# A change to a kernel

A Trainium2 kernel in raw Bass. Each change is traced through the code before it is run; then its result is given, and at the end why.

## The inputs

From the reference program:

~~~python
D_MODEL = 1024
BATCH = 1
SEQ = 512
DEPTH = 1
N_MEM = 256
GDN_HEADS = 8
GDN_DK = 128
GDN_DV = 128
GDN_KW = GDN_HEADS * GDN_DK
GDN_VW = GDN_HEADS * GDN_DV
SHORT_CONV = 4
CHUNK = 64
CONV_CH = D_MODEL
CONV_WIDTH = 31
XATTN_HEADS = 4
XATTN_HD = D_MODEL // XATTN_HEADS
D_FF = 2816
QKV_W = 2 * GDN_KW + GDN_VW
IN_SIZES = (QKV_W, GDN_VW, GDN_HEADS, GDN_HEADS, 2 * CONV_CH, 2 * D_MODEL)
IN_WIDTH = QKV_W + GDN_VW + 2 * GDN_HEADS + 2 * CONV_CH + 2 * D_MODEL
DN_ALPHA = (2 * DEPTH) ** 0.25
DN_BETA = (8 * DEPTH) ** -0.25
LN_EPS = 1e-5
RMS_EPS = 1e-6
_first_inputs = first_inputs
_narrow_inputs = first_inputs
D_MIX = 2 * D_MODEL
SSD_WIDTH = D_MIX // 2
SSD_HEAD_DIM = 64
SSD_HEADS = SSD_WIDTH // SSD_HEAD_DIM
SSD_GROUPS = 2
SSD_HPG = SSD_HEADS // SSD_GROUPS
SSD_STATE = 128
SSD_CONV = 5
SSD_CHUNK = 64
XBC_WIDTH = SSD_WIDTH + 2 * SSD_GROUPS * SSD_STATE
HG_WIDTH = D_MIX - SSD_WIDTH
HG_EXPAND = 128
HG_HEADS = HG_WIDTH // HG_EXPAND
HG_DK = HG_EXPAND
def setup_inputs(seed=0):
    out = dict(first_inputs(seed))
    for name, value in second_inputs(seed + 1).items():
        if name != "x":
            out[name + "_2"] = value
    for name, value in third_inputs(seed + 2).items():
        if name != "x":
            out[name + "_3"] = value
    return out
def setup_inputs(seed=0):
    import zlib
    import numpy as np
    out = dict(_drawn_inputs(seed))
    spreads = {}
    factors = {'d_skip_2': 62.518, 'e_sgu_ln_b_3': 2.696}
    for name, (base, spread) in spreads.items():
        noise = np.random.default_rng([zlib.crc32(name.encode()), seed]).standard_normal(out[name].shape)
        drawn = base * np.exp(spread * noise) if base else spread * noise
        out[name] = __import__('jax').numpy.asarray(drawn.astype(out[name].dtype))
    for name, factor in factors.items():
        out[name] = (out[name] * factor).astype(out[name].dtype)
    return out
~~~

## The kernel

This version passes the check below. Parts that the changes do not touch are left out, as marked.

~~~python
import math
from contextlib import ExitStack
from itertools import zip_longest
import concourse.bass as bass
from concourse import mybir
F32 = mybir.dt.float32
U32 = mybir.dt.uint32
ALU = mybir.AluOpType
ACT = mybir.ActivationFunctionType
AX = mybir.AxisListType.X
MUL, ADD, SUB, MAX, MIN = ALU.mult, ALU.add, ALU.subtract, ALU.max, ALU.min
TOK = 512
NT = 4
D = 1024
# ... lines 15 to 20 stand in the diff
          ("b_conv_out", 8), ("ln2_g", 8), ("ln2_b", 8), ("ln3_g", 8), ("ln3_b", 8),
          ("ln4_g", 8), ("ln4_b", 8), ("ada_b_2", 48), ("norm_mix_w_2", 8), ("norm_mlp_w_2", 8),
          ("conv_w_2", 60), ("conv_b_2", 12), ("ssd_norm_w_2", 8), ("hg_lower_bounds_2", 16),
          ("hg_norm_w_2", 1), ("final_norm_w_2", 8), ("e_norm_g_3", 8), ("e_conv_w_3", 24),
          ("e_sgu_ln_g_3", 8), ("e_sgu_ln_b_3", 8), ("o_norm_g_3", 8), ("o_mu_3", 50),
# ... lines 26 to 37 left out
        self.dry, self.at, self.count = True, {}, {}
# ... lines 39 to 44 left out
        self.at[step] = (sem, self.count[sem.name])
        return sem
class Counting:
    def op(self, *args, **kwargs):
# ... lines 49 to 62 stand in the diff
        if name == "dve":
            self.pick, self.recip, self.scan = eng.copy_predicated, eng.reciprocal, eng.tensor_tensor_scan
            self.reduce = eng.tensor_reduce
    def wait_ge(self, sem, value):
        if sem is not None and self.seen.get(sem.name, 0) < value:
            self.seen[sem.name] = value
            self.e.wait_ge(sem, value)
    def inc(self, sem, *step):
        self.at.add(sem, 1, step)
        self.latest = self.at.at[step]
        return sem
    def also(self, *step):
        self.at.at[step] = self.latest
# ... lines 76 to 90 left out
        before = self.user.get(k)
# ... lines 92 to 100 left out
    def __init__(self, name, W, c0, nf, nk, X, ready, tok=False):
        self.name, self.W, self.c0, self.nf, self.nk, self.X, self.ready = name, W, c0, nf, nk, X, ready
# ... lines 103 to 112 left out
def staggered(gens, between=iter(()), n=0):
    active = []
    gens = list(gens)
    while gens or active:
        if gens:
            active.append(gens.pop(0))
        active = [g for g in active if next(g, True) is None]
        for _ in range(n):
            next(between, None)
def c3(a):
    return a.rearrange("p (c b) -> p c b", b=128)
def assemble(nc, ctx, io, out):
    at = Marks()
    def sb(name, shape):
        return ctx.enter_context(nc.sbuf_tensor(name, shape, F32))
    sem = {}
# ... lines 129 to 139 left out
    T = [sb(f"tmp{i}", [128, 516])[:, :] for i in range(8)]
    t512 = [t[:, 0:TOK] for t in T]
# ... lines 142 to 150 left out
    def const(name):
        i = CONSTS.index(name)
# ... lines 153 to 155 left out
    def prow(name):
        o = 0
        for n, k in ROWS:
            if n == name:
# ... lines 160 to 165 stand in the diff
        for q in ENGINES:
            if ("fence", q, *step) in at.at:
                e.wait_ge(*at("fence", q, *step))
# ... lines 169 to 173 left out
    def pe_pair(pe, g, j):
        s, m, n = sem["pe", "dense"], min(2, g.nf - j), g.X.ap.shape[2]
        into = [banks.take(g.name, j + f) for f in range(m)]
        for kg in range(0, g.nk, 8):
            kk = min(8, g.nk - kg)
# ... lines 179 to 181 left out
            for f in range(m):
# ... lines 183 to 185 left out
                for k in range(kk):
                    pe.wait_ge(*at(*g.ready, kg + k))
# ... lines 188 to 213 left out
    def pe_tok(pe, g, ncols):
        s = sem["pe", "dense"]
        for j in range(0, ncols, 256):
# ... lines 217 to 220 left out
            for t in range(g.X.ap.shape[2] // 128):
# ... lines 222 to 224 left out
                for k in range(g.nk):
                    pe.wait_ge(*at(*g.ready, k))
# ... lines 227 to 230 left out
    def sp_weights(sp):
        for (g, j, kg), slot, before in weights.order:
# ... lines 233 to 235 left out
            if before:
                sp.wait_ge(*at("w used", before[0].name, *before[1:]))
# ... lines 238 to 240 left out
            else:
                kk, m = min(8, g.nk - kg), min(2, g.nf - j)
# ... lines 243 to 248 left out
    def pe_sum(pe, name, aps, ready, lhsT=None):
        b, before = banks.take(*name)
        if before:
            pe.wait_ge(*at("out", *before))
        for k, a in enumerate(aps):
            pe.wait_ge(*at(*ready[k]))
            i = pe.mm(PS[b][:, 0:a.shape[1]], ones if lhsT is None else lhsT, a, start=k == 0, stop=k == len(aps) - 1)
        i.then_inc(pe.inc(sem["pe", "norm"], "mm", *name), 1)
    def pe_squares(pe, name, nt):
        b, before = banks.take("squares", name)
        if before:
            pe.wait_ge(*at("out", *before))
        for k in range(nt):
            pe.wait_ge(*at("square", name, k))
            pe.mm(PS[b], ones, t512[1 + k % 3], start=k == 0, stop=k == nt - 1).then_inc(
                pe.inc(sem["pe", "norm"], "mm", "squares", name, k), 1)
    def act_squares(a, name, X, ready, nt):
        for k in range(nt):
            a.wait_ge(*at(*ready, k))
# ... lines 268 to 316 stand in the diff
                v.tt(out(k), X(k), t512[4], MUL).then_inc(v.inc(s, "scaled", name, k), 1)
            else:
                v.stt(out(k), X(k), scale(k), t512[4], MUL, MUL).then_inc(v.inc(s, "rms", name, k), 1)
    def pe_head_norm(pe, name, i):
# ... lines 321 to 327 stand in the diff
        if i >= 4:
# ... lines 329 to 347 stand in the diff
        for j in range(1, taps):
            v.wait_ge(*at("tap", j - 1, *step))
# ... lines 350 to 355 stand in the diff
        a.wait_ge(*at("exp", name))
        a.act(tmp, tmp, ACT.Ln, bias=1.0).then_inc(a.inc(s, "log", name), 1)
    X = mem(0, 8)
    io_ = io
    H1 = mem(4096, 22)
    def ffn_gemms(name, n, ready):
        return (Gemm(name + " g", io_[f"ffn{n}_wg"], 0, 22, 8, X, ready),
                Gemm(name + " u", io_[f"ffn{n}_wu"], 0, 22, 8, X, ready),
                Gemm(name + " d", io_[f"ffn{n}_wd"], 0, 8, 22, H1, ("out", name + " u")))
    def pe_ffn(pe, name, n, ready):
        g, u, d = ffn_gemms(name, n, ready)
# ... lines 367 to 371 left out
    def act_ffn(a, name, before):
        s = sem["act", "dense"]
        after(a, *before)
        for f in range(22):
            a.wait_ge(*at("mm", name + " g", f))
            a.act(H1(f), bank(name + " g", f), ACT.Silu).then_inc(a.inc(s, "out", name + " g", f), 1)
# ... lines 378 to 386 left out
    def dve_residual(v, name, ready):
        for f in range(8):
            v.wait_ge(*at(*ready, f))
# ... lines 390 to 396 left out
    def pe_inverse(pe, s, name, x, MT, Dm, DT, fwd, n=4):
        h, halves, one = inv_parts(fwd)
        def transposed(step, src, ready):
# ... lines 400 to 402 left out
            pe.wait_ge(*at(*ready))
# ... lines 404 to 497 left out
    Yc, Q = mem(25840, 8), mem(4096, 24)
# ... lines 499 to 505 left out
    O1 = View(Q.ap[:, 0:8, :])
# ... lines 507 to 520 left out
    def act_mod(a):
# ... lines 522 to 525 left out
        def out(f, b):
            a.wait_ge(*at("mm", "mod", f))
            a.act(md[:, f:f + 1], b, ACT.Identity, bias=par("ada_b_2", f)).then_inc(a.inc(s, "out", "mod", f), 1)
        yield from out_gemm(G_mod, out)
    def dve_mod(v):
        s = sem["dve", "mod"]
        yield from out_gemm(G_mod, None)
        v.wait_ge(*at("out", "mod", 47))
# ... lines 534 to 536 left out
    def pe_mixers(pe):
# ... lines 538 to 544 left out
        mod = pe_gemm(pe, G_mod)
# ... lines 546 to 557 left out
    def act_mixers(a):
        s = sem["act", "conv"]
# ... lines 560 to 565 left out
        for f in range(8):
            for i in range(3):
# ... lines 568 to 573 left out
                a.copy(src[:, 3:515], bank(f"qkv{f}", i)).then_inc(a.inc(s, "out", f"qkv{f}", i), 1)
                a.wait_ge(*at("conv4", q))
                a.act(Q(q), t512[q % 4], ACT.Silu).then_inc(a.inc(s, "q", q), 1)
            if f % 2:
                for i in range(2):
                    a.wait_ge(*at("mm", f"gc{f // 2}", i))
                    a.act(GC(f - 1 + i), bank(f"gc{f // 2}", i), ACT.Sigmoid).then_inc(
# ... lines 581 to 587 stand in the diff
            a.wait_ge(*at("mm", "ab", t, 0))
            a.copy(ab[:, t, :], bank("ab", t, 0)[:, 0:16]).then_inc(a.inc(s, "out", "ab", t, 0), 1)
        a.wait_ge(*at("dt in"))
        act_softplus(a, s, "gdn dt", gl, ab_tmp)
        a.act(g_al, prow("gdn_a_log"), ACT.Exp).then_inc(a.inc(s, "gdn a"), 1)
        a.wait_ge(*at("out", "ab", 3, 0))
        a.act(be, ab[:, :, 8:16], ACT.Sigmoid).then_inc(a.inc(s, "beta"), 1)
        act_gdn(a, mod)
        s = sem["act", "gdn"]
        after(a, "gdn")
# ... lines 598 to 604 stand in the diff
        a.fence("mix")
    def dve_mixers(v):
        s = sem["dve", "conv"]
        after(v, "ln1")
        v.fill(Cp.ap[:, :, 0:30], 0.0).then_inc(v.inc(s, "cp pad"), 1)
        for i in range(4):
            v.fill(pad4[i][:, 0:3], 0.0).then_inc(v.inc(s, "pads", i), 1)
# ... lines 612 to 615 left out
        for f in range(8):
            for i in range(3):
# ... lines 618 to 621 left out
                dve_conv(v, s, ("conv4", q), t512[q % 4], pad4[q % 4], 4, lambda j: par("gdn_conv_qkv", 24 * j + q))
            v.wait_ge(*at("out", "glu lin", f))
            v.wait_ge(*at("cp pad"))
            dve_conv(v, s, ("conv31", f), Yc(f), Cp(f), 31, lambda j: par("conv_dw_w", 8 * j + f),
# ... lines 626 to 632 stand in the diff
            v.stt(YC(f), bank("conv out", f), par("b_conv_out", f), GC(f), ADD, MUL).then_inc(
                v.inc(s, "out", "conv out", f), 1)
        v.fence("conv out")
        v.wait_ge(*at("out", "ab", 3, 0))
        v.tt(gl, ab[:, :, 0:8], mid(prow("gdn_dt_bias"), 4), ADD).then_inc(v.inc(s, "dt in"), 1)
        v.wait_ge(*at("log", "gdn dt"))
# ... lines 639 to 642 left out
        dve_gdn(v, mod)
        s = sem["dve", "gdn"]
        def gated(h, r):
            v.stt(O1(h), O1(h), par("gdn_norm_g"), r, MUL, MUL).then_inc(v.inc(s, "o normed", h), 1)
# ... lines 647 to 653 stand in the diff
            v.tt(GA(f), GA(f), bank("gdn out", f), MUL).then_inc(v.inc(s, "out", "gdn out", f), 1)
            v.wait_ge(*at("out", "gdn out", f))
            v.tt(YC(f), YC(f), GA(f), ADD).then_inc(v.inc(s, "mixed", f), 1)
        dve_residual(v, "mix", x1)
        v.fence("mix")
# ... lines 659 to 667 left out
    def pe_gdn_prepare(pe, c):
# ... lines 669 to 680 left out
        b, before = banks.take("gdn e", c)
# ... lines 682 to 688 left out
        for half in range(2):
            for kind in range(4):
# ... lines 691 to 693 left out
                for i in range(4):
                    h = 4 * half + i
                    o = PS[b][:, i * 128:(i + 1) * 128]
                    if kind < 2:
                        pe.wait_ge(*at("q normed", h))
                        pe.wait_ge(*at("q normed", 8 + h))
                        t = pe.mm(o, Q.ap[:, 8 + h, ts_], Q.ap[:, (8 if kind == 0 else 0) + h, ts_], start=True, stop=True)
                    else:
                        f = (8 if kind == 2 else 16) + h
                        pe.wait_ge(*(at("q normed", f) if f < 16 else at("q", f)))
# ... lines 704 to 830 left out
    def act_gdn_steps(a, c):
        s = sem["act", "gdn"]
        ts_ = slice(c * 128, (c + 1) * 128)
        for half in range(2):
# ... lines 835 to 838 left out
            a.copy(vn_at.ap[:, hs, :], c3(bank("gdn vn", c, half))).then_inc(a.inc(s, "out", "gdn vn", c, half), 1)
            yield
            a.wait_ge(*at("mm", "gdn o", c, half))
            a.copy(O1.ap[:, hs, ts_], c3(bank("gdn o", c, half))).then_inc(a.inc(s, "out", "gdn o", c, half), 1)
# ... lines 843 to 846 left out
    def dve_gdn_steps(v, c):
# ... lines 848 to 850 left out
        for half in range(2):
# ... lines 852 to 863 left out
            if c < NT - 1:
# ... lines 865 to 875 left out
                v.also("out", "gdn ds", c, half)
# ... lines 877 to 884 left out
    def pe_gdn(pe, mod):
        staggered([pe_head_norm(pe, "qk", i) for i in range(16)], mod, 3)
        run(mod)
        pe.fence("gdn norms")
# ... lines 889 to 895 stand in the diff
        gdn_rounds(a, act_gdn_prepare, act_gdn_steps)
    def dve_gdn(v, mod):
# ... lines 898 to 904 stand in the diff
        gdn_rounds(v, dve_gdn_prepare, dve_gdn_steps)
    M = mem(33856, 8, 256)
# ... lines 907 to 912 left out
    G_xq = Gemm("xq", io["w_xq"], 0, 8, 8, X, ("ln", "ln2"))
    G_xo = Gemm("xo", io["w_xo"], 0, 8, 8, O2, ("out", "xo in"))
    def pe_xattn(pe):
# ... lines 916 to 944 left out
        for f in range(8):
# ... lines 946 to 952 left out
            m.then_inc(pe.inc(s, "mm", "xo in", f), 1)
# ... lines 954 to 1005 left out
    Y2 = mem(8448, 16)
# ... lines 1007 to 1163 left out
    def act_ssd(a):
        s = sem["act", "ssd"]
        after(a, "ffn2")
        for f in range(12):
# ... lines 1168 to 1172 left out
            a.copy(src[:, 2:514], bank("xbc", f)).then_inc(a.inc(s, "out", "xbc", f), 1)
            V, k = conv5(f)
            a.wait_ge(*at("conv5", f))
            a.act(V(k), t512[f % 4], ACT.Silu, bias=par("conv_b_2", f)).then_inc(a.inc(s, "xbc", f), 1)
        for t in range(NT):
            a.wait_ge(*at("mm", "dt", t, 0))
            a.copy(s_raw[:, t, :], bank("dt", t, 0)[:, 0:16]).then_inc(a.inc(s, "out", "dt", t, 0), 1)
        a.act(s_an, prow("a_log_2"), ACT.Exp).then_inc(a.inc(s, "ssd a"), 1)
# ... lines 1181 to 1195 left out
        for d in range(2):
            for n, c in enumerate(ssd_order(d)):
# ... lines 1198 to 1201 left out
                a.act(Ex, bank("ssd e", d, c)[:, 0:48], ACT.Exp).then_inc(a.inc(s, "out", "ssd e", d, c), 1)
                for q in range(4):
                    a.wait_ge(*at("mm", "ssd w", d, c, q))
                    a.act(W.ap[:, 4 * q:4 * q + 4, :], c3(bank("ssd w", d, c, q)), ACT.Exp).then_inc(
                        a.inc(s, "out", "ssd w", d, c, q), 1)
                a.fence("ssd", d, n)
        after(a, "ssd", 1, 3)
        for f in range(8):
# ... lines 1210 to 1216 stand in the diff
        for i in range(4):
            v.fill(pad5[i][:, 0:2], 0.0).then_inc(v.inc(s, "pad5", i), 1)
            v.fill(pad5[i][:, 514:516], 0.0).then_inc(v.inc(s, "pads5", i), 1)
        for f in range(12):
# ... lines 1221 to 1223 left out
            dve_conv(v, s, ("conv5", f), t512[f % 4], pad5[f % 4], 5, lambda j: par("conv_w_2", 12 * j + f))
        v.wait_ge(*at("out", "dt", 3, 0))
        for d in range(2):
            v.tt(s_dt[d], s_raw, mid(prow("dt_bias_2")[:, 16 * d:16 * d + 16], 4), ADD).then_inc(
                v.inc(s, "dt raw", d), 1)
            v.wait_ge(*at("log", ("ssd dt", d)))
# ... lines 1230 to 1244 left out
        for d in range(2):
            incl, rest, msk = ssd_masks(d)
            for n, c in enumerate(ssd_order(d)):
# ... lines 1248 to 1265 left out
                for g in range(2):
# ... lines 1267 to 1279 left out
                    if n < NT - 1:
# ... lines 1281 to 1291 left out
                        v.also("out", "ssd ds", d, c, g)
                v.fence("ssd", d, n)
        for f in range(8):
            v.wait_ge(*at("out", "z2", f))
            v.wait_ge(*at("mm", "ssd ytp", f))
# ... lines 1297 to 1303 stand in the diff
    HB = mem(21264, 1, 96).ap[:, 0, :]
    HV, HQ, KH, LF = mem(17168, 4, 1024), mem(21392, 8), mem(25488, 2), mem(26512, 2)
    Pf = [mem(27536 + 516 * i, 4, 129).ap for i in range(2)]
# ... lines 1307 to 1335 left out
        b, before = banks.take("hg kt", i)
# ... lines 1337 to 1342 left out
    def act_hg_prepare(a, i):
# ... lines 1344 to 1347 left out
        if h % 2 == 0:
            def out(f, b):
# ... lines 1350 to 1352 left out
                a.copy(LF(f % 2), b).then_inc(a.inc(s, "out", G_hf[d].name, f), 1)
# ... lines 1354 to 1359 left out
        a.act(q, q, ACT.Exp, scale=-1.0).then_inc(a.inc(s, "hg exp", i), 1)
        yield
        a.wait_ge(*at("hg exp", i))
        a.act(q, q, ACT.Ln, bias=1.0).then_inc(a.inc(s, "hg ln", i), 1)
# ... lines 1364 to 1368 left out
        a.act(r, q, ACT.Identity, bias=hcol(48, i)).then_inc(a.inc(s, "hg r", i), 1)
        yield
        a.wait_ge(*at("hg r", i))
        a.act(q, r, ACT.Abs, bias=hcol(64, i)).then_inc(a.inc(s, "hg abs 2", i), 1)
        a.wait_ge(*at("hg abs 2", i))
        a.act(q, q, ACT.Exp, scale=-1.0).then_inc(a.inc(s, "hg exp 2", i), 1)
        yield
        a.wait_ge(*at("hg exp 2", i))
        a.act(q, q, ACT.Ln, bias=1.0).then_inc(a.inc(s, "hg ln 2", i), 1)
# ... lines 1378 to 1442 left out
        b, before = banks.take("hg a", i)
# ... lines 1444 to 1543 left out
    def act_hg_chain(a, i):
# ... lines 1545 to 1547 left out
        if i < 8:
            a.wait_ge(*at("mm", "hg o", i))
            a.copy(Y2(8 + i), bank("hg o", i)).then_inc(a.inc(sem["act", "hgrn"], "out", "hg o", i), 1)
        yield
    def dve_hg_chain(v, i):
        s, h, k2 = sem["dve", "hgrn"], i % 8, i % 2
        S = SR[k2]
        for n, c in enumerate(hg_order(i)):
            if n < NT - 1:
# ... lines 1557 to 1567 left out
                v.also("out", "hg ds", i, n)
            elif i >= 8:
                v.wait_ge(*at("out", "hg o", h))
                v.wait_ge(*at("mm", "hg o", i))
                v.tt(Y2(8 + h), Y2(8 + h), bank("hg o", i), ADD).then_inc(v.inc(s, "out", "hg o", i), 1)
            yield
    def pe_hgrn(pe):
# ... lines 1575 to 1577 left out
        staggered([pe_head_norm(pe, "hg", h) for h in range(8)])
        run(pe_gemm(pe, G_hg))
    def act_hgrn(a):
# ... lines 1581 to 1586 stand in the diff
        a.wait_ge(*at("hg bounds", 8))
        a.act(HB[:, 48:64], HB[:, 32:48], ACT.Ln).then_inc(a.inc(s, "hg bounds", 9), 1)
        for j in range(0, 1024, 256):
            for t in range(NT):
                a.wait_ge(*at("mm", "hv", t, j))
                a.copy(HV.ap[:, t, j:j + 256], bank("hv", t, j)[:, 0:256]).then_inc(a.inc(s, "out", "hv", t, j), 1)
        for f in range(8):
# ... lines 1594 to 1600 stand in the diff
                a.wait_ge(*at("y2", 8 + f - 4))
            a.wait_ge(*at("mm", "hg gate", f))
            a.act(t512[2 * (f % 4)], bank("hg gate", f), ACT.Silu).then_inc(a.inc(s, "out", "hg gate", f), 1)
# ... lines 1604 to 1606 left out
    def dve_hgrn(v):
# ... lines 1608 to 1611 left out
        for i in range(2):
            v.fill(Pf[i][:, :, 0:1], 0.0).then_inc(v.inc(s, "hg p0", i), 1)
        v.wait_ge(*at("hg bounds", 1))
        v.recip(HB[:, 16:32], HB[:, 0:16]).then_inc(v.inc(s, "hg bounds", 2), 1)
# ... lines 1616 to 1620 left out
        v.ts(HB[:, 16:32], HB[:, 0:16], 1e-30, 2.0 ** 50, MAX, MUL).then_inc(v.inc(s, "hg bounds", 5), 1)
        v.ts(HB[:, 32:48], HB[:, 0:16], -1.0, 1.0, MUL, ADD).then_inc(v.inc(s, "hg bounds", 8), 1)
        v.wait_ge(*at("hg bounds", 6))
        v.ts(HB[:, 16:32], HB[:, 16:32], -50 * math.log(2.0), None, ADD).then_inc(v.inc(s, "hg bounds", 7), 1)
        v.wait_ge(*at("hg bounds", 7))
        v.wait_ge(*at("hg bounds", 9))
        v.ts(HB[:, 64:80], HB[:, 16:32], -1.0, None, MUL).then_inc(v.inc(s, "hg bounds"), 1)
# ... lines 1628 to 1634 stand in the diff
            v.tt(Y2(8 + f), Y2(8 + f), t512[2 * (f % 4)], MUL).then_inc(v.inc(s, "y2", 8 + f), 1)
    e_in = io["e_w_in_3"]
    H3 = mem(4096, 8)
    Y3, V3, U3 = mem(8192, 16), mem(16384, 8), mem(20480, 2)
# ... lines 1639 to 1641 left out
    G_even = {n: Gemm("even " + n, e_in, k * D, 8, 8, H3, ("rms", "even"))
              for n, k in (("x", 0), ("b", 1), ("c", 2), ("z", 3), ("u", 4), ("v", 5), ("s", 6))}
    G_eout = Gemm("even out", io["e_w_out_3"], 0, 8, 16, Y3, ("y3",))
    def pe_even(pe):
        s = sem["pe", "even"]
        input_here("sgu")
# ... lines 1648 to 1653 left out
        for f in range(8):
# ... lines 1655 to 1657 left out
            pe.wait_ge(*at("ln", "sgu", f))
            for c in range(NT):
                t = pe.tp(PS[b][:, c * 128:(c + 1) * 128], V3.ap[:, f, c * 128:(c + 1) * 128], ident)
            t.then_inc(pe.inc(s, "mm", "sgu tp", f), 1)
# ... lines 1662 to 1664 left out
            pe.wait_ge(*at("sgu weights"))
            pe.wait_ge(*at("out", "sgu tp", f))
            for c in range(NT):
                t = pe.mm(PS[b][:, c * 128:(c + 1) * 128], t512[f][:, c * 128:(c + 1) * 128], GW(f), start=True, stop=True)
            t.then_inc(pe.inc(s, "mm", "sgu", f), 1)
# ... lines 1670 to 1672 left out
    def act_even(a):
        s = sem["act", "even"]
        act_rms(a, "even", X, x3)
# ... lines 1676 to 1682 stand in the diff
                if f > 3:
                    a.wait_ge(*at("conv3", f - 4))
                a.wait_ge(*at("mm", "even x", f))
                a.copy(pad3[j // 2 % 2].ap[:, f % 2, 1:513], bank("even x", f)).then_inc(
                    a.inc(s, "out", "even x", f), 1)
            for f in (j, j + 1):
                if f > 1:
                    a.wait_ge(*at("y3", f - 2))
                a.wait_ge(*at("mm", "even z", f))
                a.act(U3(f % 2), bank("even z", f), ACT.Silu).then_inc(a.inc(s, "out", "even z", f), 1)
        for f in range(8):
            a.wait_ge(*at("mm", "sgu tp", f))
            a.copy(t512[f], bank("sgu tp", f)).then_inc(a.inc(s, "out", "sgu tp", f), 1)
        for f in range(8):
            a.wait_ge(*at("y3", 6 + f if f < 2 else 8 + f - 2))
            a.wait_ge(*at("mm", "even s", f))
            a.act(U3(f % 2), bank("even s", f), ACT.Silu).then_inc(a.inc(s, "out", "even s", f), 1)
# ... lines 1700 to 1706 stand in the diff
        for j in range(0, 8, 2):
            src = pad3[j // 2 % 2]
            for f in (j, j + 1):
                x = src.ap[:, f % 2, 1:513]
                v.wait_ge(*at("out", "even x", f))
                v.wait_ge(*at("mm", "even c", f))
                v.tt(x, x, bank("even c", f), MUL).then_inc(v.inc(s, "out", "even c", f), 1)
                v.wait_ge(*at("out", "even c", f))
                dve_conv(v, s, ("conv3", f), Y3(f), src(f % 2), 3, lambda i: par("e_conv_w_3", 8 * i + f))
            for f in (j, j + 1):
                v.wait_ge(*at("conv3", f))
                v.wait_ge(*at("mm", "even b", f))
                v.tt(Y3(f), Y3(f), bank("even b", f), MUL).then_inc(v.inc(s, "out", "even b", f), 1)
            for f in (j, j + 1):
                v.wait_ge(*at("out", "even b", f))
                v.wait_ge(*at("out", "even z", f))
                v.tt(Y3(f), Y3(f), U3(f % 2), MUL).then_inc(v.inc(s, "y3", f), 1)
        v.wait_ge(*at("sgu bias"))
        for f in range(8):
            v.wait_ge(*at("mm", "sgu", f))
            v.tt(c3(Y3(8 + f)), c3(bank("sgu", f)), mid(GB(f), 4), ADD).then_inc(v.inc(s, "out", "sgu", f), 1)
        for f in range(8):
            v.wait_ge(*at("out", "sgu", f))
            v.wait_ge(*at("mm", "even u", f))
            v.tt(Y3(8 + f), Y3(8 + f), bank("even u", f), MUL).then_inc(v.inc(s, "out", "even u", f), 1)
        for f in range(8):
            v.wait_ge(*at("out", "even u", f))
            v.wait_ge(*at("out", "even s", f))
            v.tt(Y3(8 + f), Y3(8 + f), U3(f % 2), MUL).then_inc(v.inc(s, "y3", 8 + f), 1)
        for f in range(8):
            v.wait_ge(*at(*x3, f))
            v.wait_ge(*at("mm", "even out", f))
            v.tt(X(f), X(f), bank("even out", f), ADD).then_inc(v.inc(s, "out", "even out", f), 1)
# ... lines 1740 to 1850 left out
    r_x = [mem(33330 + 512 * i, 1)(0) for i in range(2)]
# ... lines 1852 to 1857 left out
    t_sg, t_al, t_kk, t_rs, t_k, t_r, t_v = (t512[i] for i in (0, 1, 6, 7, 5, 0, 2))
# ... lines 1859 to 1878 left out
    def pe_rw_products(pe, i):
        s, ft, d, u = sem["pe", "rwkv"], i // 2, i % 2, i % 2
# ... lines 1881 to 1899 left out
        for k, (src, ready) in enumerate(((t_v, ("rw v", i)), (FM(2), ("rw f3", i)), (FM(3), ("rw f4", i)))):
# ... lines 1901 to 1903 left out
            pe.wait_ge(*at(*ready))
# ... lines 1905 to 1920 left out
    def act_rw_products(a, i):
        s, ft, d, u = sem["act", "rwkv"], i // 2, i % 2, i % 2
# ... lines 1923 to 1928 left out
        a.act(t_sg, bank("rw w", i), ACT.Sigmoid, bias=par("o_w0_3", 8 * d + ft)).then_inc(
# ... lines 1930 to 1932 left out
        a.act(t_al, bank("rw a", i), ACT.Sigmoid, bias=par("o_a0_3", 8 * d + ft)).then_inc(
            a.inc(s, "out", "rw a", i), 1)
        yield
        yield
# ... lines 1937 to 1942 stand in the diff
        a.act(u3(s3), tot, ACT.Exp, scale=-C0).then_inc(a.inc(s, "rw s3", i), 1)
        yield
        a.wait_ge(*at("rw pc", i))
        a.act(t_ep, t_pc, ACT.Exp, scale=-C0).then_inc(a.inc(s, "rw ep", i), 1)
        a.act(t_en, t_pc, ACT.Exp, scale=C0).then_inc(a.inc(s, "rw en", i), 1)
# ... lines 1948 to 1950 left out
        act_shifted(a, s, ("rw k", i), t_k, 8 + ft, d)
        yield
        a.wait_ge(*at("rw kk raw", i))
# ... lines 1954 to 1960 stand in the diff
        yield
        act_shifted(a, s, ("rw r", i), t_r, ft, d)
        yield
        yield
        act_shifted(a, s, ("rw v", i), t_v, 16 + ft, d)
# ... lines 1966 to 1969 left out
        for k in range(3):
            a.wait_ge(*at("mm", "rw tp", i, k))
            a.copy(VK(k), bank("rw tp", i, k)).then_inc(a.inc(s, "out", "rw tp", i, k), 1)
# ... lines 1973 to 1975 left out
    def dve_rw_products(v, i):
        s, ft, d, u = sem["dve", "rwkv"], i // 2, i % 2, i % 2
# ... lines 1978 to 2000 left out
        dve_shifted(v, s, ("rw k", i), t_k, 8 + ft, d)
# ... lines 2002 to 2004 left out
            after(v, "rw", i - 2)
        v.ts(FM(0), t_k, par("o_k_k_3", ft), None, MUL).then_inc(v.inc(s, "rw kk raw", i), 1)
# ... lines 2007 to 2014 stand in the diff
        v.wait_ge(*at("rw kk", i))
        v.wait_ge(*at("out", "rw a", i))
        v.tt(FM(3), FM(0), t_al, MUL).then_inc(v.inc(s, "rw b", i), 1)
        v.ts(t_al, t_al, par("o_k_a_3", ft), om(50 + ft), MUL, ADD).then_inc(v.inc(s, "rw al", i), 1)
# ... lines 2019 to 2032 left out
        v.stt(t_k, t_k, par("o_r_k_3", ft), t_r, MUL, MUL).then_inc(v.inc(s, "rw kr", i), 1)
# ... lines 2034 to 2040 left out
        else:
            v.tt(t_kk, bank("rw bonus", i), t_v, MUL).then_inc(v.inc(s, "out", "rw bonus", i), 1)
            v.wait_ge(*at("out", "rw bonus", i))
            v.tt(bon, bon, t_kk, ADD).then_inc(v.inc(s, "rw bonus", ft), 1)
# ... lines 2045 to 2054 left out
    def pool_rwkv(p):
        after(p, "p")
        for i in range(16):
            if i > 1:
                after(p, "rw", i - 2)
            for k in range(8):
                p.fill(MSs[i % 2][k // 4](k % 4), 0.0).then_inc(p.inc(sem["pool", "rwkv"], "rw zero", i, k), 1)
    def pe_rw_steps(pe, i):
        s, ft, d, u = sem["pe", "rwkv"], i // 2, i % 2, i % 2
# ... lines 2064 to 2123 left out
    def act_rw_steps(a, i):
        s, ft, d = sem["act", "rwkv"], i // 2, i % 2
# ... lines 2126 to 2129 left out
        for n in range(NT):
            for hd in range(2):
                a.wait_ge(*at("mm", "rw rhs", i, n, hd))
                a.copy(RS[:, 64 * hd:64 * hd + 64], bank("rw rhs", i, n, hd)[:, 0:64]).then_inc(
# ... lines 2134 to 2138 left out
                yield
        if d == 0:
            return
# ... lines 2142 to 2149 stand in the diff
        s1, s2, s3, _ = r_sm[i % 4]
        if i:
            after(v, "rw", i - 1)
        for hd in range(2):
            v.wait_ge(*at("out", "rw ms", i, 4 * hd))
        for _ in zip(*[dve_inverse(v, s, ("rw", i, hd), r_x[hd], MS[hd](0), DI(2 * hd), DI(2 * hd + 1), d == 0)
# ... lines 2156 to 2159 left out
        for n, c in enumerate(ssd_order(d)):
            if n:
                v.wait_ge(*at("rw s", i, n - 1))
                v.ts(RS_S1, RS_S, s1[:, c:c + 1], None, MUL).then_inc(v.inc(s, "rw s in", i, n), 1)
            yield
            v.wait_ge(*at("mm", "rw u", i, n))
            v.ts(RS[:, 128:256], bank("rw u", i, n)[:, 0:128], -1.0, None, MUL).then_inc(v.inc(s, "out", "rw u", i, n), 1)
            yield
            yield
            if n < NT - 1:
                b = bank("rw ds", i, n)[:, 0:64]
                if n:
                    v.ts(RS_S, RS_S, s3[:, c:c + 1], None, MUL).then_inc(v.inc(s, "rw s old", i, n), 1)
# ... lines 2173 to 2175 left out
                else:
                    v.wait_ge(*at("mm", "rw ds", i, n))
                    t = v.ts(RS_S, b, s2[:, c:c + 1], None, MUL)
                t.then_inc(v.inc(s, "rw s", i, n), 1)
                v.also("out", "rw ds", i, n)
                yield
        for hd in range(2):
            yh, b = Y4.ap[H2[hd], ft, :], bank("rw y", i, hd)[H2[hd], :]
# ... lines 2184 to 2186 left out
        if d == 0:
            return
        v.wait_ge(*at("out", "rw y", i, 1))
# ... lines 2190 to 2199 stand in the diff
        v.wait_ge(*at("rw bonus", ft))
        v.stt(Y4(ft), Y4(ft), par("o_lnx_b_3", ft), bon, ADD, ADD).then_inc(v.inc(s, "rw out", ft), 1)
    def pe_rwkv(pe):
# ... lines 2203 to 2215 left out
    def dve_rwkv(v):
# ... lines 2217 to 2219 left out
        v.ts(OM[:, 0:50], mu, -1.0, 1.0, MUL, ADD).then_inc(v.inc(s, "rw mix mu"), 1)
        v.ts(OM[:, 50:58], params[:, PCOL["o_k_a_3"]:PCOL["o_k_a_3"] + 8], -1.0, 1.0, MUL, ADD).then_inc(
            v.inc(s, "rw mix"), 1)
        v.fill(Pc[:, :, 0:1], 0.0).then_inc(v.inc(s, "rw pc pad"), 1)
# ... lines 2224 to 2226 left out
    def sp_input(sp, name):
# ... lines 2228 to 2235 left out
        if name == "sgu":
# ... lines 2237 to 2240 left out
            sp.e.dma_start(GW.ap, io["sguw"]).then_inc(at.add(inputs["sguw"], 16, ("sgu weights",)), 16)
# ... lines 2242 to 2264 left out
    def tensor_program(eng):
# ... lines 2266 to 2268 left out
        pe_ln(pe, "ln1", X, ("out", "ffn1 d"))
        pe.fence("ln1")
        pe_mixers(pe)
        pe_ln(pe, "ln2", X, ("out", "mix"))
        pe_xattn(pe)
        pe_ln(pe, "ln3", X, ("out", "xo"))
        pe_ffn(pe, "ffn2", 2, ("ln", "ln3"))
        pe_ln(pe, "ln4", X, ("out", "ffn2 d"))
        pe_block2(pe)
        pe.fence("b2")
        pe_even(pe)
        pe_odd(pe)
# ... lines 2281 to 2295 stand in the diff
        act_odd(a)
# ... lines 2297 to 2311 stand in the diff
        dve_odd(v)
    def pool_program(eng):
        p = Engine("pool", eng, at)
# ... lines 2315 to 2376 left out
~~~

## The check

Each version is built for the chip and then run in the instruction-level simulator with its race detector on. The run must end, and the outputs must be finite and agree with the reference within bounds. A version can fail by a data race, a semaphore race, a deadlock, NaN or inf, wrong values, a read of memory that it has not written, or a refusal by the build. The simulator fills memory that was never written with NaN and refuses most reads of bytes that still belong to an earlier tile.

## Change 1, to the kernel above

~~~diff
--- before.py
+++ after.py
@@ -15,6 +15,8 @@
 ALPHA = 2.0 ** 0.25
 C0 = math.exp(-0.5)
 LEVELS = [1, 2, 4, 8, 16, 32, 64]
+LN_EXP = "natural_log_exp_and_others"
+EPS = (1e-5, 1e-6, 64e-5)
 ENGINES = ("pe", "act", "dve", "pool")
 PARAMS = [("c_2", 8), ("ln1_g", 8), ("ln1_b", 8), ("gdn_conv_qkv", 96), ("gdn_norm_g", 1),
           ("conv_dw_w", 248), ("conv_dw_b", 8), ("conv_ln_g", 8), ("conv_ln_b", 8),
@@ -49,14 +51,14 @@
         return self
     matmul = transpose = activation = copy = tensor_copy = tensor_tensor = tensor_scalar = op
     scalar_tensor_tensor = copy_predicated = memset = reciprocal = tensor_tensor_scan = op
-    tensor_reduce = dma_start = then_inc = wait_ge = op
+    tensor_reduce = dma_start = then_inc = wait_ge = preload_act_table_set = op
 class Engine:
     def __init__(self, name, eng, at):
         self.name, self.e, self.at, self.seen, self.latest = name, eng, at, {}, (None, 0)
         if name == "pe":
             self.mm, self.tp = eng.matmul, eng.transpose
         elif name == "act":
-            self.act, self.copy = eng.activation, eng.copy
+            self.act, self.copy, self.tables_of = eng.activation, eng.copy, eng.preload_act_table_set
         elif name in ("dve", "pool"):
             self.tt, self.ts, self.stt = eng.tensor_tensor, eng.tensor_scalar, eng.scalar_tensor_tensor
             self.move, self.fill = eng.tensor_copy, eng.memset
@@ -160,6 +162,8 @@
                 return rows[:, o:o + k]
             o += k
     ident, ones = const("ident"), const("ones")
+    eps_sb = sb("eps", [128, len(EPS)])
+    eps_col = lambda x: eps_sb[:, EPS.index(x):EPS.index(x) + 1]
     def bank(*step):
         return PS[banks.of.get(step, 0)]
     def after(e, *step):
@@ -268,49 +272,47 @@
             if k >= 3:
                 a.wait_ge(*at("mm", "squares", name, k - 3))
             a.act(t512[1 + k % 3], X(k), ACT.Square).then_inc(a.inc(sem["act", "norm"], "square", name, k), 1)
-    def act_root(a, name, out):
+    def act_rstd(a, name, out, scale, eps, nt):
+        s = sem["act", "norm"]
+        a.wait_ge(*at("mm", "squares", name, nt - 1))
+        a.tables_of(LN_EXP)
+        a.act(out, bank("squares", name), ACT.Ln, bias=eps_col(eps), scale=scale).then_inc(
+            a.inc(s, "out", "squares", name), 1)
         a.wait_ge(*at("out", "squares", name))
-        a.act(out, out, ACT.Sqrt).then_inc(a.inc(sem["act", "norm"], "root", name), 1)
-    def dve_rstd(v, name, out, scale, eps, nt):
-        s = sem["dve", "norm"]
-        v.wait_ge(*at("mm", "squares", name, nt - 1))
-        v.ts(out, bank("squares", name), scale, eps, MUL, ADD).then_inc(v.inc(s, "out", "squares", name), 1)
-        v.wait_ge(*at("root", name))
-        v.recip(out, out).then_inc(v.inc(s, "rstd", name), 1)
-        v.wait_ge(*at("rstd", name))
+        a.act(out, out, ACT.Exp, scale=-0.5).then_inc(a.inc(s, "rstd", name), 1)
     def pe_ln(pe, name, X, ready):
         pe_sum(pe, ("mean", name), [X(k) for k in range(8)], [(*ready, k) for k in range(8)])
         pe_squares(pe, name, 8)
-    def act_ln(a, name, X, g, bias, func=ACT.Identity):
+    def act_ln(a, name, X, g, bias, eps, func=ACT.Identity):
         s = sem["act", "norm"]
         a.wait_ge(*at("mm", "mean", name))
         a.act(t512[0], bank("mean", name), ACT.Copy, scale=1.0 / D).then_inc(a.inc(s, "out", "mean", name), 1)
         act_squares(a, name, X, ("centred", name), 8)
-        act_root(a, name, t512[4])
+        act_rstd(a, name, t512[4], 1.0 / D, eps, 8)
         for k in range(8):
             a.wait_ge(*at("scaled", name, k))
             a.act(X(k), X(k), func, bias=par(bias, k), scale=par(g, k)).then_inc(a.inc(s, "ln", name, k), 1)
-    def dve_ln(v, name, X, ready, eps):
+    def dve_ln(v, name, X, ready):
         s = sem["dve", "norm"]
         v.wait_ge(*at("out", "mean", name))
         for k in range(8):
             v.wait_ge(*at(*ready, k))
             v.tt(X(k), X(k), t512[0], SUB).then_inc(v.inc(s, "centred", name, k), 1)
-        dve_rstd(v, name, t512[4], 1.0 / D, eps, 8)
+        v.wait_ge(*at("rstd", name))
         for k in range(8):
             v.wait_ge(*at("centred", name, k))
             v.tt(X(k), X(k), t512[4], MUL).then_inc(v.inc(s, "scaled", name, k), 1)
     def act_rms(a, name, X, ready, nt=8, out=None, bias=None, scale=None):
         act_squares(a, name, X, ready, nt)
-        act_root(a, name, t512[4])
+        act_rstd(a, name, t512[4], 1.0 / (128 * nt), 1e-6, nt)
         if bias is not None:
             for k in range(nt):
                 a.wait_ge(*at("scaled", name, k))
                 a.act(out(k), out(k), ACT.Identity, bias=bias(k), scale=scale(k)).then_inc(
                     a.inc(sem["act", "norm"], "rms", name, k), 1)
-    def dve_rms(v, name, X, ready, out, scale=None, eps=1e-6, nt=8):
+    def dve_rms(v, name, X, ready, out, scale=None, nt=8):
         s = sem["dve", "norm"]
-        dve_rstd(v, name, t512[4], 1.0 / (128 * nt), eps, nt)
+        v.wait_ge(*at("rstd", name))
         for k in range(nt):
             v.wait_ge(*at(*ready, k))
             if scale is None:
@@ -321,7 +323,7 @@
         yield
         pe_sum(pe, ("head", name, i), [t512[2 * (i % 4)]], [("head square", name, i)])
         yield
-    def act_head_norm(a, name, i, x, ready):
+    def act_head_norm(a, name, i, x, ready, scale):
         s, q, r = sem["act", "norm"], t512[2 * (i % 4)], t512[2 * (i % 4) + 1]
         for step in ready:
             a.wait_ge(*at(*step))
@@ -329,19 +331,17 @@
             a.wait_ge(*at("mm", "head", name, i - 4))
         a.act(q, x, ACT.Square).then_inc(a.inc(s, "head square", name, i), 1)
         yield
+        a.wait_ge(*at("mm", "head", name, i))
+        a.act(r, bank("head", name, i), ACT.Ln, bias=eps_col(1e-6), scale=scale).then_inc(
+            a.inc(s, "out", "head", name, i), 1)
         a.wait_ge(*at("out", "head", name, i))
-        a.act(r, r, ACT.Sqrt).then_inc(a.inc(s, "head root", name, i), 1)
-        yield
-    def dve_head_norm(v, name, i, scale, eps, then):
-        s, r = sem["dve", "norm"], t512[2 * (i % 4) + 1]
-        yield
-        v.wait_ge(*at("mm", "head", name, i))
-        v.ts(r, bank("head", name, i), scale, eps, MUL, ADD).then_inc(v.inc(s, "out", "head", name, i), 1)
-        yield
-        v.wait_ge(*at("head root", name, i))
-        v.recip(r, r).then_inc(v.inc(s, "head rstd", name, i), 1)
+        a.act(r, r, ACT.Exp, scale=-0.5).then_inc(a.inc(s, "head rstd", name, i), 1)
+        yield
+    def dve_head_norm(v, name, i, then):
+        yield
+        yield
         v.wait_ge(*at("head rstd", name, i))
-        then(i, r)
+        then(i, t512[2 * (i % 4) + 1])
     def dve_conv(v, s, step, out, src, taps, w, bias=None):
         v.ts(out, src[:, 0:TOK], w(0), bias if bias is not None else 0.0, MUL, ADD).then_inc(
             v.inc(s, "tap", 0, *step), 1)
@@ -350,6 +350,7 @@
             v.stt(out, src[:, j:j + TOK], w(j), out, MUL, ADD).then_inc(v.inc(s, "tap", j, *step), 1)
         v.also(*step)
     def act_softplus(a, s, name, x, tmp):
+        a.tables_of(LN_EXP)
         a.act(tmp, x, ACT.Abs).then_inc(a.inc(s, "abs", name), 1)
         a.wait_ge(*at("abs", name))
         a.act(tmp, tmp, ACT.Exp, scale=-1.0).then_inc(a.inc(s, "exp", name), 1)
@@ -581,7 +582,7 @@
                         a.inc(s, "out", f"gc{f // 2}", i), 1)
         mod = act_mod(a)
         run(steps_of(mod, 40))
-        act_ln(a, "conv ln", Yc, "conv_ln_g", "conv_ln_b", ACT.Silu)
+        act_ln(a, "conv ln", Yc, "conv_ln_g", "conv_ln_b", 1e-5, ACT.Silu)
         a.fence("conv out")
         after(a, "conv out")
         for t in range(NT):
@@ -598,7 +599,8 @@
         for f in range(8):
             a.wait_ge(*at("mm", "z", f))
             a.act(Z1(f), bank("z", f), ACT.Silu).then_inc(a.inc(s, "out", "z", f), 1)
-        staggered([act_head_norm(a, "o1", i, O1(i), [("o done", c, i // 4) for c in range(NT)]) for i in range(8)])
+        a.tables_of(LN_EXP)
+        staggered([act_head_norm(a, "o1", i, O1(i), [("o done", c, i // 4) for c in range(NT)], 1.0 / 128) for i in range(8)])
         for f in range(8):
             a.wait_ge(*at("mm", "ga", f))
             a.act(GA(f), bank("ga", f), ACT.Sigmoid).then_inc(a.inc(s, "out", "ga", f), 1)
@@ -626,7 +628,7 @@
                      bias=par("conv_dw_b", f))
         mod = dve_mod(v)
         run(steps_of(mod, 40))
-        dve_ln(v, "conv ln", Yc, ("conv31",), 1e-5)
+        dve_ln(v, "conv ln", Yc, ("conv31",))
         for f in range(8):
             v.wait_ge(*at("out", f"gc{f // 2}", f % 2))
             v.wait_ge(*at("mm", "conv out", f))
@@ -647,7 +649,7 @@
             v.wait_ge(*at("o normed", h))
             v.wait_ge(*at("out", "z", h))
             v.tt(O1(h), O1(h), Z1(h), MUL).then_inc(v.inc(s, "gated", h), 1)
-        staggered([dve_head_norm(v, "o1", i, 1.0 / 128, 1e-6, gated) for i in range(8)])
+        staggered([dve_head_norm(v, "o1", i, gated) for i in range(8)])
         for f in range(8):
             v.wait_ge(*at("out", "ga", f))
             v.wait_ge(*at("mm", "gdn out", f))
@@ -889,7 +891,8 @@
         gdn_rounds(pe, pe_gdn_prepare, pe_gdn_steps)
         input_here("after gdn")
     def act_gdn(a, mod):
-        staggered([act_head_norm(a, "qk", i, Q(i), [("q", i)]) for i in range(16)], mod, 3)
+        a.tables_of(LN_EXP)
+        staggered([act_head_norm(a, "qk", i, Q(i), [("q", i)], 1.0) for i in range(16)], mod, 3)
         run(mod)
         a.fence("gdn norms")
         after(a, "gdn norms")
@@ -898,7 +901,7 @@
         s = sem["dve", "gdn"]
         def scaled(i, r):
             v.stt(Q(i), Q(i), 128 ** -0.5 if i < 8 else 1.0, r, MUL, MUL).then_inc(v.inc(s, "q normed", i), 1)
-        staggered([dve_head_norm(v, "qk", i, 1.0, 1e-6, scaled) for i in range(16)], mod, 3)
+        staggered([dve_head_norm(v, "qk", i, scaled) for i in range(16)], mod, 3)
         run(mod)
         v.fence("gdn norms")
         after(v, "gdn norms")
@@ -1210,7 +1213,7 @@
             a.wait_ge(*at("mm", "z2", f))
             a.act(Z2(f), bank("z2", f), ACT.Silu).then_inc(a.inc(s, "out", "z2", f), 1)
         act_squares(a, "ssd", Z2, ("z2 y",), 8)
-        act_root(a, "ssd", t512[4])
+        act_rstd(a, "ssd", t512[4], 1.0 / 1024, 1e-6, 8)
         a.fence("ssd")
     def dve_ssd(v):
         s = sem["dve", "ssd"]
@@ -1297,7 +1300,7 @@
             v.tt(Z2(f), Z2(f), bank("ssd ytp", f), MUL).then_inc(v.inc(s, "out", "ssd ytp", f), 1)
             v.also("z2 y", f)
         after(v, "ssd", 1, 3)
-        dve_rstd(v, "ssd", t512[4], 1.0 / 1024, 1e-6, 8)
+        v.wait_ge(*at("rstd", "ssd"))
         for k in range(8):
             v.stt(Y2(k), Z2(k), par("ssd_norm_w_2", k), t512[4], MUL, MUL).then_inc(v.inc(s, "y2", k), 1)
         v.fence("ssd")
@@ -1581,6 +1584,7 @@
         s = sem["act", "hgrn"]
         after(a, "ssd")
         a.wait_ge(*at("hg bounds", 0))
+        a.tables_of(LN_EXP)
         a.act(HB[:, 0:16], HB[:, 0:16], ACT.Exp).then_inc(a.inc(s, "hg bounds", 1), 1)
         a.wait_ge(*at("hg bounds", 5))
         a.act(HB[:, 16:32], HB[:, 16:32], ACT.Ln).then_inc(a.inc(s, "hg bounds", 6), 1)
@@ -1594,7 +1598,8 @@
             a.wait_ge(*at("mm", "hq", f))
             a.copy(HQ(f), bank("hq", f)).then_inc(a.inc(s, "out", "hq", f), 1)
         hg_rounds(a, act_hg_prepare, act_hg_levels, act_hg_chain)
-        staggered([act_head_norm(a, "hg", h, Y2(8 + h), [("out", "hg o", 8 + h)]) for h in range(8)])
+        a.tables_of(LN_EXP)
+        staggered([act_head_norm(a, "hg", h, Y2(8 + h), [("out", "hg o", 8 + h)], 1.0 / 128) for h in range(8)])
         for f in range(8):
             a.wait_ge(*at("mm", "head", "hg", 4 + f % 4))
             if f > 3:
@@ -1628,7 +1633,7 @@
         hg_rounds(v, dve_hg_prepare, dve_hg_levels, dve_hg_chain)
         def normed(h, r):
             v.stt(Y2(8 + h), Y2(8 + h), par("hg_norm_w_2"), r, MUL, MUL).then_inc(v.inc(s, "hg normed", h), 1)
-        staggered([dve_head_norm(v, "hg", h, 1.0 / 128, 1e-6, normed) for h in range(8)])
+        staggered([dve_head_norm(v, "hg", h, normed) for h in range(8)])
         for f in range(8):
             v.wait_ge(*at("hg normed", f))
             v.wait_ge(*at("out", "hg gate", f))
@@ -1676,7 +1681,7 @@
         for f in range(8):
             a.wait_ge(*at("mm", "even v", f))
             a.copy(V3(f), bank("even v", f)).then_inc(a.inc(s, "out", "even v", f), 1)
-        act_ln(a, "sgu", V3, "e_sgu_ln_g_3", "e_sgu_ln_b_3")
+        act_ln(a, "sgu", V3, "e_sgu_ln_g_3", "e_sgu_ln_b_3", 1e-5)
         for j in range(0, 8, 2):
             for f in (j, j + 1):
                 a.wait_ge(*at("pad3", j // 2 % 2))
@@ -1700,7 +1705,7 @@
     def dve_even(v):
         s = sem["dve", "even"]
         dve_rms(v, "even", X, x3, H3, scale=lambda k: par("e_norm_g_3", k))
-        dve_ln(v, "sgu", V3, ("out", "even v"), 1e-5)
+        dve_ln(v, "sgu", V3, ("out", "even v"))
         for i in range(2):
             v.fill(pad3[i].ap[:, :, 0:1], 0.0).then_inc(v.inc(s, "pad3 left", i), 1)
             v.fill(pad3[i].ap[:, :, 513:514], 0.0).then_inc(v.inc(s, "pad3", i), 1)
@@ -1937,6 +1942,7 @@
         if i > 3:
             after(a, "rw", i - 4)
         a.wait_ge(*at("rw tail", i))
+        a.tables_of(LN_EXP)
         a.act(u3(s1), mdl if d == 0 else u3(s3), ACT.Exp, scale=-C0).then_inc(a.inc(s, "rw s1", i), 1)
         a.act(u3(s2), u3(s3) if d == 0 else mdl, ACT.Exp, scale=-C0).then_inc(a.inc(s, "rw s2", i), 1)
         a.wait_ge(*at("rw s2", i))
@@ -1954,7 +1960,9 @@
         a.act(t_kk, FM(0), ACT.Square).then_inc(a.inc(s, "rw kk square", i), 1)
         yield
         a.wait_ge(*at("out", "rw kk", i))
-        a.act(t_rs, t_rs, ACT.Sqrt).then_inc(a.inc(s, "rw kk root", i), 1)
+        a.act(t_rs, t_rs, ACT.Ln).then_inc(a.inc(s, "rw kk log", i), 1)
+        a.wait_ge(*at("rw kk log", i))
+        a.act(t_rs, t_rs, ACT.Exp, scale=-0.5).then_inc(a.inc(s, "rw kk rstd", i), 1)
         yield
         yield
         yield
@@ -2007,8 +2015,6 @@
         yield
         v.wait_ge(*at("mm", "rw kk", i))
         v.ts(t_rs, bank("rw kk", i), 1.0, 1e-12, MUL, MAX).then_inc(v.inc(s, "out", "rw kk", i), 1)
-        v.wait_ge(*at("rw kk root", i))
-        v.recip(t_rs, t_rs).then_inc(v.inc(s, "rw kk rstd", i), 1)
         v.wait_ge(*at("rw kk rstd", i))
         v.tt(FM(0), FM(0), t_rs, MUL).then_inc(v.inc(s, "rw kk", i), 1)
         yield
@@ -2142,8 +2148,11 @@
         yield
         a.wait_ge(*at("out", "rw mean", ft))
         a.act(r_x[0], Y4(ft), ACT.Square).then_inc(a.inc(s, "rw centred square", ft), 1)
+        a.wait_ge(*at("mm", "rw var", ft))
+        a.act(r_x[1], bank("rw var", ft), ACT.Ln, bias=eps_col(64e-5), scale=1.0 / 64).then_inc(
+            a.inc(s, "out", "rw var", ft), 1)
         a.wait_ge(*at("out", "rw var", ft))
-        a.act(r_x[1], r_x[1], ACT.Sqrt).then_inc(a.inc(s, "rw root", ft), 1)
+        a.act(r_x[1], r_x[1], ACT.Exp, scale=-0.5).then_inc(a.inc(s, "rw rstd", ft), 1)
     def dve_rw_steps(v, i):
         s, ft, d, u = sem["dve", "rwkv"], i // 2, i % 2, i % 2
         MS, bon = MSs[u], bons[ft % 2]
@@ -2190,10 +2199,6 @@
         v.wait_ge(*at("mm", "rw mean", ft))
         v.stt(Y4(ft), bank("rw mean", ft), -1.0 / 64, Y4(ft), MUL, ADD).then_inc(v.inc(s, "out", "rw mean", ft), 1)
         yield
-        v.wait_ge(*at("mm", "rw var", ft))
-        v.ts(r_x[1], bank("rw var", ft), 1.0 / 64, 64e-5, MUL, ADD).then_inc(v.inc(s, "out", "rw var", ft), 1)
-        v.wait_ge(*at("rw root", ft))
-        v.recip(r_x[1], r_x[1]).then_inc(v.inc(s, "rw rstd", ft), 1)
         v.wait_ge(*at("rw rstd", ft))
         v.stt(Y4(ft), Y4(ft), par("o_lnx_g_3", ft), r_x[1], MUL, MUL).then_inc(v.inc(s, "rw scaled", ft), 1)
         v.wait_ge(*at("rw scaled", ft))
@@ -2281,15 +2286,16 @@
     def scalar_program(eng):
         a = Engine("act", eng, at)
         a.wait_ge(tables, 48)
+        a.wait_ge(*at("eps", len(EPS) - 1))
         act_ffn(a, "ffn1", ("start",))
-        act_ln(a, "ln1", X, "ln1_g", "ln1_b")
+        act_ln(a, "ln1", X, "ln1_g", "ln1_b", 1e-5)
         a.fence("ln1")
         act_mixers(a)
-        act_ln(a, "ln2", X, "ln2_g", "ln2_b")
+        act_ln(a, "ln2", X, "ln2_g", "ln2_b", 1e-5)
         act_xattn(a)
-        act_ln(a, "ln3", X, "ln3_g", "ln3_b")
+        act_ln(a, "ln3", X, "ln3_g", "ln3_b", 1e-5)
         act_ffn(a, "ffn2", ("xattn",))
-        act_ln(a, "ln4", X, "ln4_g", "ln4_b")
+        act_ln(a, "ln4", X, "ln4_g", "ln4_b", 1e-5)
         act_block2(a)
         a.fence("b2")
         act_even(a)
@@ -2297,15 +2303,17 @@
     def vector_program(eng):
         v = Engine("dve", eng, at)
         v.wait_ge(tables, 48)
+        for i, x in enumerate(EPS):
+            v.fill(eps_sb[:, i:i + 1], x).then_inc(v.inc(sem["dve", "norm"], "eps", i), 1)
         dve_ffn(v, "ffn1", ("x0",))
-        dve_ln(v, "ln1", X, ("out", "ffn1 d"), 1e-5)
+        dve_ln(v, "ln1", X, ("out", "ffn1 d"))
         v.fence("ln1")
         dve_mixers(v)
-        dve_ln(v, "ln2", X, ("out", "mix"), 1e-5)
+        dve_ln(v, "ln2", X, ("out", "mix"))
         dve_xattn(v)
-        dve_ln(v, "ln3", X, ("out", "xo"), 1e-5)
+        dve_ln(v, "ln3", X, ("out", "xo"))
         dve_ffn(v, "ffn2", ("ln", "ln3"))
-        dve_ln(v, "ln4", X, ("out", "ffn2 d"), 1e-5)
+        dve_ln(v, "ln4", X, ("out", "ffn2 d"))
         dve_block2(v)
         v.fence("b2")
         dve_even(v)
~~~

### Trace

1. Inventory, in the diff's order.
- `LN_EXP`, `EPS`: a set name and three constants, 1e-5, 1e-6, 64e-5.
- `Counting` and `Engine`: `preload_act_table_set`, reached as `a.tables_of`.
- `eps_sb`: SBUF [128,3] F32, 12 bytes per partition; `eps_col` slices [128,1].
- `act_root` and `dve_rstd` become `act_rstd`. ACT now reads the "squares" bank and writes `t512[4]` with Ln, then Exp. DVE keeps one wait on "rstd".
- `act_ln`, `dve_ln`, `dve_rms`: signatures change, eps moves to ACT; `act_rms` changes only its call to `act_rstd`.
- `act_head_norm` and `dve_head_norm`: ACT reads the "head" bank and writes `r = t512[2*(i%4)+1]` twice. DVE only runs `then`.
- `act_softplus`: a table preload.
- Conv ln, o1, qk, ssd, hg and sgu call sites: new arguments and preloads.
- rwkv: a preload before the `s1` Exp; `t_rs` gets Ln and Exp on ACT with no DVE reciprocal; `r_x[1]` gets Ln and Exp on ACT from the "rw var" bank.
- Programs: ACT waits for ("eps", 2); DVE does three fills.

2. Are the eps columns written before they are read? DVE runs `v.fill(eps_sb[:, i:i + 1], x).then_inc(v.inc(sem["dve", "norm"], "eps", i), 1)` for i = 0, 1, 2. ACT runs `a.wait_ge(*at("eps", len(EPS) - 1))`, index 2, before `act_ffn`. The wait is cumulative on one DVE semaphore, so all three columns are ready. `EPS.index(x)` gets 1e-5, 1e-6 and 64e-5, all present as the same literals. A [128,1] fp32 pointer bias is legal on ScalarE, and ScalarE may read fp32 PSUM.

3. Is the arithmetic the same? Ln(scale·x + eps), then Exp(-0.5·y), gives (scale·x + eps)^-0.5, which equals the old recip(sqrt). Scales: 1/1024 for ln, 1/(128·8) for rms, 1.0 for qk, 1/128 for o1 and hg, 1/64 for rw var. Each matches the removed DVE argument. For `t_rs`, DVE still clamps with MAX 1e-12, so Ln gets about -27.6 at worst, and Exp of 13.8 gives 1e6. That is finite and the old value. The Trainium skill's ScalarE page places both exp and ln in `natural_log_exp_and_others`, so the named set suits the pair. Exp error there is some 165 ULP, around 1e-5 relative, which is small.

4. `act_rstd` on `t512[4]`: could the previous norm's DVE readers still be busy? For ln1 then conv ln, ACT waits for ("mm","squares","conv ln",7). PE waits for ("square","conv ln",7), and that Square waits for ("centred","conv ln",7). This DVE increment follows the `scaled` ops of ln1 on the same queue and on the same "dve norm" semaphore. The write of `t512[4]` is therefore behind ln1's readers. The second instruction waits for ("out","squares"), so the in-place Exp sees finished Ln data. DVE reads after "rstd". The ln form is ordered.

5. The rms form has no centring. For "even", ACT squares wait for `x3`, the ("rms", "b2 final") marks of DVE's `dve_rms`. Those operations are themselves the last readers of `t512[4]` before it. For "ssd", the squares wait for ("z2 y", k), DVE products made late in the block. The previous reader there, `b2 in`'s `scaled`, is long before in the DVE stream. Nothing opens here in the printed lines.

6. The head norm reuses buffers with period 4. For i = 0, `q = t512[0]`, `r = t512[1]`; i = 1 gives 2, 3; i = 2 gives 4, 5; i = 3 gives 6, 7; i = 4 returns to `t512[0]` and `t512[1]`. With 16 heads in qk, `t512[1]` is used by i = 0, 4, 8, 12. In the old code DVE wrote r first (`v.ts(r, bank(...))`), behind its own `then(i-4)` in queue order, and ACT's Sqrt waited for that DVE write. That chained ACT(i) behind DVE's reader of i-4. Both links are removed.

7. What orders the new ACT write? Take i = 4 in qk.
- DVE, head 0: `v.wait_ge(*at("head rstd", name, 0))`, then `v.stt(Q(0), Q(0), ..., r, MUL, MUL)`, which reads `t512[1]` and increments ("q normed", 0).
- ACT, head 4: waits for ("q", 4), an ACT mark; waits for ("mm","head","qk",0), a PE mark; Square into `t512[0]`; waits for ("mm","head","qk",4); then `a.act(r, bank("head", name, i), ACT.Ln, ...)` writes `t512[1]`.
Does ("mm","head","qk",4) imply DVE finished? `pe_sum` waits for ("out", *before), the earlier bank user, and for ("head square","qk",4), which is ACT. The head banks' "out" is now an ACT increment. `pe_head_norm` is printed in full around that call (`yield`, `pe_sum`, `yield`) and names no DVE mark.

8. Could `mod`, interleaved three steps per round, supply the link? `act_mod` waits for ("mm","mod",f) and releases with ("out","mod",f), both between PE and ACT. `dve_mod` passes None to `out_gemm`, and waits only for ("out","mod",47). The weight stream waits for "w used", a PE mark. A bank's older user before this phase could have been a DVE one, but that release precedes ("q normed", 0), so it says nothing of head 0's read. No printed wait in ACT or PE between heads 0 and 4 names "q normed" or any later DVE mark. Some lines of `act_mod` and `pe_gemm` are left out, but the same question can be asked where no mod runs.

9. o1, eight heads, `staggered` without `between`: ACT's ready marks are ("o done", c, i//4), from the finished recurrence, before any gating. DVE head 0 reads `t512[1]` in `gated` and increments ("o normed", 0). ACT head 4 writes `t512[1]` after only ("mm","head","o1",0) and ("mm","head","o1",4). The same gap stands, closed by no line. For hg, ready is ("out","hg o",8+h), again older than `normed`. ACT head 7, the last, overwrites `t512[7]` while DVE head 3 may still read it.

10. Correction to any comfort from distance: ACT may be four heads ahead only if DVE lags, and DVE has few operations in this phase. Values may thus come out right by timing. Still, no semaphore path joins the two accesses, and engines run independently as the Trainium skill's architecture overview states. A detector that works by order sees a write after read on `t512[1]` without an edge.

11. rwkv places. `t_rs`: DVE writes it with ("out","rw kk"); ACT waits for that, Ln, waits for its log mark, Exp, increments ("rw kk rstd", i); DVE waits and multiplies. `r_x[1]`: ACT waits for ("mm","rw var",ft), whose input Square follows DVE's ("out","rw mean", ft), so earlier DVE work on `r_x` is done. Its next DVE use is `rw scaled`, which waits for ("rw rstd", ft), and any later DVE or PE use comes after `rw scaled` in DVE's stream. Both are chained.

12. Weighing. Marks all have producers and no cycle appears: ACT lost waits on DVE and DVE waits only on rstd marks. Operands are legal and values agree. The remaining fault is the four-deep reuse of `r`, met first in qk at head 4 and repeated in o1 and hg. It is a missing edge on every schedule, so the forecast is a data race on `t512[1]` between ACT's Ln and DVE's `stt`.

Verdict before the run: it fails with a data race (chance of passing: 8 in 100).

### Result

The version failed with a data race.

~~~text
RaceCondition: Single-core race (core 0)
WRITE(tmp1) without proper synchronization with prior op READ(tmp1) which is DVE instruction #434, but this WRITE is only synchronized with DVE instructions through #431.
Prior Instruction I-18255 : DVE TensorScalarPtr wait:S[act_norm]>=41 out=[dt.float32@main_set+4096:[[37179, 128], [1, 512]]] in=[dt.float32@main_set+4096:[[37179, 128], [1, 512]], 0.08838834764831845, dt.float32@tmp1_set:[[516, 128], [1, 512]]] op0=AluOpType.mult reverse0=False op1=AluOpType.mult reverse1=False apply_transpose=False is_tensor_scalar_addr=False is_scalar_tensor_tensor=True is_tensor_tensor_scan=False negate_second_output=False  update:S[dve_gdn]++1
Current Instruction I-14004 : ACT Activation wait:S[pe_norm]>=23 out=[dt.float32@tmp1_set:[[516, 128], [1, 512]]] in=[dt.float32@ps4_set:[[512, 128], [1, 512]], dt.float32@eps_set+1:[[3, 128], [1, 1]], 1, 0] func=ActivationFunctionType.Ln  update:S[act_norm]++1
~~~

## Trying a fix

Step 7 found this. DVE #434, waiting on `act_norm` 41, is head 0's `stt` reading `tmp1`; ACT's Ln, waiting on `pe_norm` 23, overwrites it, ordered only through DVE #431. Shared helpers must supply head i-4's reader mark, mending step 9's o1 and hg too.

~~~diff
--- before.py
+++ after.py
@@ -333,4 +333,6 @@
         yield
         a.wait_ge(*at("mm", "head", name, i))
+        if i >= 4:
+            a.wait_ge(*at("head read", name, i - 4))
         a.act(r, bank("head", name, i), ACT.Ln, bias=eps_col(1e-6), scale=scale).then_inc(
             a.inc(s, "out", "head", name, i), 1)
@@ -343,4 +345,5 @@
         v.wait_ge(*at("head rstd", name, i))
         then(i, t512[2 * (i % 4) + 1])
+        v.also("head read", name, i)
     def dve_conv(v, s, step, out, src, taps, w, bias=None):
         v.ts(out, src[:, 0:TOK], w(0), bias if bias is not None else 0.0, MUL, ADD).then_inc(
~~~

The alias takes the last DVE increment of `then`, at or after the read of `r`, so ACT's Ln for head i follows it in qk, o1 and hg. Deadlock is unlikely: head i-4's "head rstd" precedes the wait in ACT's stream, and the old Sqrt wait reached further. The main risk is a further race on the scratch in left-out lines, likeliest where hg's rounds end. Chance of passing: 83 in 100.

The patched version passed the check.

The pass confirms that the wait on `"head read"` removes the race in the simulator; the patched version was not run on a chip. The patch cures the fault and keeps Ln and Exp on ACT. In o1 the alias falls on `"gated"`, so ACT also waits for the multiply by `Z1(h)`, which does not read `r`. No run tested o1 or hg alone.

## Why change 1 failed

A write needs an ordering path from another engine's prior read of the same bytes; the message itself reports that this one has none. Before the change DVE wrote `r` first, behind its own reader in its queue, and ACT's Sqrt waited for that write.

The Trainium skill's architecture overview says that engines run in parallel and synchronize only through semaphores, so a chip could overwrite `r` early; whether that timing occurs was not run.

The trace in hindsight. Steps 6 and 7 decided it, and both hold: the period of four, the removed DVE write, and the lack of any DVE mark between ACT's head 4 and head 0's reader.

Step 5 rests on left-out lines for what `x3` is, and for its claim that `b2 in`'s `scaled` is the last reader of `t512[4]` before ssd. Step 8 rests partly on left-out parts of `act_mod` and `pe_gemm`; the message settles that doubt for qk.

The message did not report the gap that step 9 names for o1 and hg. The patched version closes it there through the shared `act_head_norm` and `dve_head_norm`. Its pass shows no further fault in the change's other placements, for the simulator only.

To carry over. When the first write of a rotating buffer moves from the engine that also reads it to another engine, check that the new writer is ordered, by its own wait or through a chain of waits, after the reader of the buffer's previous round.
